# A change to a kernel

A Trainium2 kernel in Tile. Each change is traced through the code before it is run; then its result is given, and at the end why.

## The inputs

From the reference program:

~~~python
D_MODEL = 1024
BATCH = 1
SEQ = 512
DEPTH = 2
HEAD_DIM = 64
N_HEADS = D_MODEL // HEAD_DIM
MIX_WIDTH = N_HEADS * HEAD_DIM
NSA_HEADS = N_HEADS // 2
NSA_KV = 2
NSA_GROUP = NSA_HEADS // NSA_KV
FOX_HEADS = N_HEADS // 4
SB_HEADS = N_HEADS - NSA_HEADS - FOX_HEADS
ROPE_DIM = HEAD_DIM // 4
ROPE_THETA = 500000.0
CMP_LEN = 32
CMP_STRIDE = 16
CMP_HIDDEN = 2 * HEAD_DIM
SEL_LEN = 64
SEL_TOPN = 16
WINDOW = 512
FORCE_SCORE = 1.0e4
Q_BLOCK = 128
SEL_Q_BLOCK = 64
N_GROUPS = 4
EXPERTS_PER_GROUP = 8
N_EXPERTS = N_GROUPS * EXPERTS_PER_GROUP
EXPERT_TOPK = 2
D_EXPERT = D_MODEL // 2
MOE_CHUNK = 256
EPS = 1e-6
NEG = -1e30
KV_W = NSA_KV * HEAD_DIM
IN_SIZES = (NSA_HEADS * HEAD_DIM, KV_W, KV_W, KV_W, KV_W, KV_W, KV_W, NSA_HEADS * 3,
            FOX_HEADS * HEAD_DIM, FOX_HEADS * HEAD_DIM, FOX_HEADS * HEAD_DIM, FOX_HEADS,
            SB_HEADS * HEAD_DIM, SB_HEADS * HEAD_DIM, SB_HEADS * HEAD_DIM)
D_IN = sum(IN_SIZES)
_drawn_inputs = setup_inputs
def setup_inputs(seed: int = 0) -> dict:
    key = jax.random.key(seed)
    ks = jax.random.split(key, 24)
    L, D = DEPTH, D_MODEL
    def nrm(k, shape, s):
        return s * jax.random.normal(k, shape, jnp.float32)
    return {
        'x': nrm(ks[0], (BATCH, SEQ, D), 1.0),
        'c': nrm(ks[1], (BATCH, D), 1.0),
        'norm1_g': 1.0 + nrm(ks[2], (L, D), 0.02),
        'norm2_g': 1.0 + nrm(ks[3], (L, D), 0.02),
        'ada_w': nrm(ks[4], (L, D, 6 * D), 0.5 * D ** -0.5),
        'ada_b': nrm(ks[5], (L, 6 * D), 0.02),
        'w_in': nrm(ks[6], (L, D, D_IN), D ** -0.5),
        'b_forget': 2.0 + nrm(ks[7], (L, FOX_HEADS), 0.1),
        'cmp_pos_k': nrm(ks[8], (L, CMP_LEN, HEAD_DIM), 0.1),
        'cmp_w1_k': nrm(ks[9], (L, CMP_LEN * HEAD_DIM, CMP_HIDDEN), (CMP_LEN * HEAD_DIM) ** -0.5),
        'cmp_w2_k': nrm(ks[10], (L, CMP_HIDDEN, HEAD_DIM), CMP_HIDDEN ** -0.5),
        'cmp_pos_v': nrm(ks[11], (L, CMP_LEN, HEAD_DIM), 0.1),
        'cmp_w1_v': nrm(ks[12], (L, CMP_LEN * HEAD_DIM, CMP_HIDDEN), (CMP_LEN * HEAD_DIM) ** -0.5),
        'cmp_w2_v': nrm(ks[13], (L, CMP_HIDDEN, HEAD_DIM), CMP_HIDDEN ** -0.5),
        'out_norm_g': 1.0 + nrm(ks[14], (L, MIX_WIDTH), 0.02),
        'w_out': nrm(ks[15], (L, MIX_WIDTH, D), MIX_WIDTH ** -0.5),
        'router_group_w': nrm(ks[16], (L, D, N_GROUPS), D ** -0.5),
        'router_group_b': nrm(ks[17], (L, N_GROUPS), 0.01),
        'router_expert_w': nrm(ks[18], (L, D, N_EXPERTS), D ** -0.5),
        'router_expert_b': nrm(ks[19], (L, N_EXPERTS), 0.01),
        'expert_w1': nrm(ks[20], (L, N_EXPERTS, D, D_EXPERT), D ** -0.5),
        'expert_w3': nrm(ks[21], (L, N_EXPERTS, D, D_EXPERT), D ** -0.5),
        'expert_w2': nrm(ks[22], (L, N_EXPERTS, D_EXPERT, D), D_EXPERT ** -0.5),
        'final_g': 1.0 + nrm(ks[23], (D,), 0.02),
    }
def setup_inputs(seed=0):
    import zlib
    import numpy as np
    out = dict(_drawn_inputs(seed))
    spreads = {}
    factors = {'norm1_g': 4.274,
     'norm2_g': 3.572,
     'b_forget': 5.503,
     'cmp_pos_k': 8.0,
     'out_norm_g': 4.489,
     'router_group_b': 8.0,
     'router_expert_b': 7.085,
     'final_g': 2.903}
    for name, (base, spread) in spreads.items():
        noise = np.random.default_rng([zlib.crc32(name.encode()), seed]).standard_normal(out[name].shape)
        drawn = base * np.exp(spread * noise) if base else spread * noise
        out[name] = __import__('jax').numpy.asarray(drawn.astype(out[name].dtype))
    for name, factor in factors.items():
        out[name] = (out[name] * factor).astype(out[name].dtype)
    return out
~~~

## The kernel

This version passes the check below. Parts that the changes do not touch are left out, as marked.

~~~python
import math
from contextlib import ExitStack
import numpy as np
import concourse.bass as bass
import concourse.tile as tile
from concourse import mybir
from concourse.bass import ds
F32 = mybir.dt.float32
F32R = mybir.dt.float32r
BF = mybir.dt.bfloat16
I32 = mybir.dt.int32
AF = mybir.ActivationFunctionType
OP = mybir.AluOpType
AX = mybir.AxisListType.X
PSUM = bass.MemoryType.PSUM
D, S, L = 1024, 512, 2
NE, DE = 32, 512
EPS = 1e-6
NEG = -1e30
NK = D // 128
NT = S // 128
THETA = 500000.0
LOG_EXP = "natural_log_exp_and_others"
C_ID, C_SEL, C_PM, C_VALID, C_COS, C_SIN, C_CCOS, C_CSIN, C_TRI, C_IOTA, C_I16 = (
    0, 128, 129, 130, 131, 643, 1155, 1219, 1283, 1411, 1476)
C_ONE = C_TRI + 127
CF_W = 1492
B_ID, B_CAU, B_STR, B_CMP, B_LT, B_BLK, B_FOX, B_E32 = 0, 128, 256, 384, 512, 640, 768, 1280
CB_W = 1344
S_N1, S_N2, S_ON, S_RB, S_BF, S_PE, S_WR, S_W2K, S_W2V, S_ADA = (
    0, 8, 16, 24, 60, 64, 96, 384, 512, 576)
SM_W = 608
MOD = {"sh1": 0, "sc1": 1, "g1": 2, "sh2": 3, "sc2": 4, "g2": 5}
def constants():
# ... lines 35 to 39 left out
    def tables(pos):
        ang = pos.astype(np.float32)[None, :] * inv[d % 8].astype(np.float32)[:, None]
        c, s = np.cos(ang), np.sin(ang)
        c[d >= 16] = 1.0
        s[d < 8] *= -1
        s[d >= 16] = 0.0
        return c, s
    cf[:, C_COS:C_COS + 512], cf[:, C_SIN:C_SIN + 512] = tables(np.arange(512))
    end = np.tile(np.arange(32) * 16 + 31, 2)
    cf[:, C_CCOS:C_CCOS + 64], cf[:, C_CSIN:C_CSIN + 64] = tables(end)
    cf[:, C_TRI:C_TRI + 128] = p[:, None] <= p[None, :]
    cf[:, C_IOTA:C_IOTA + 65] = np.arange(65)
    cf[:, C_PM] = p % 64 + 1
    cf[::32, C_SEL] = 1.0
    cf[:, C_VALID] = p >= 31
    cf[:, C_I16:C_I16 + 16] = np.arange(16)
    cb = np.zeros((128, CB_W), np.float32)
    k = np.arange(128)
    cb[:, B_ID:B_ID + 128] = np.eye(128)
    cb[:, B_CAU:B_CAU + 128] = np.where(k[None, :] > p[:, None], NEG, 0.0)
    cb[:, B_STR:B_STR + 128] = np.where(k[None, :] >= p[:, None], NEG, 0.0)
    n = np.arange(32)
    for i in range(4):
        bad = (16 * n[None, :] + 31 > 128 * i + p[:, None]) | (n[None, :] == 31)
        cb[:, B_CMP + 32 * i:B_CMP + 32 * i + 32] = np.where(bad, NEG, 0.0)
    cb[:, B_LT:B_LT + 128] = p[:, None] < k[None, :]
    cb[:, B_BLK:B_BLK + 128] = ((p[:, None] // 64) == (k[None, :] // 64)) / 64.0
    for h in range(4):
        cb[h, B_FOX + 128 * h:B_FOX + 128 * h + 128] = 1.0
        cb[32 + h, B_FOX + 128 * h:B_FOX + 128 * h + 128] = 1.0
    e = np.arange(32)
    cb[e, B_E32 + e] = 1.0
    cb[e, B_E32 + 32 + (e ^ 1)] = 1.0
    return cf, cb
RING, RING2 = 3, 5
BUFS = {"L": 18, "W": 8, "P": 4, "o": 6, "us": 4}
SLOTS = {"ring": RING, "ring2": RING2}
ROT = [i ^ 8 if i < 16 else i for i in range(32)]
ADA = (0, 50)
UNITS = ("sb", "nsa", "fox")
class K:
    def __init__(self, ctx, tc, a, taps=None, layers=(0, 1), moe=True):
        self.ctx, self.tc, self.nc, self.a = ctx, tc, tc.nc, a
        self.taps = taps or {}
        self.layers, self.moe_on = layers, moe
        self.P = ctx.enter_context(tc.tile_pool(name="persist", bufs=1))
        self.free = {"ring": RING}
        self.pools = {"ring": ctx.enter_context(tc.tile_pool(name="ring", bufs=RING))}
        self.tiles, self.todo = {}, []
        self.pend = None
        self.flip = 0
        self.plan()
        self.run()
    def steps(self, l):
        first = l == self.layers[0]
        ada = [("ada", l, nm, c) for nm in ("g1", "sh2", "sc2", "g2") for c in range(2)]
        if first and len(self.layers) > 1:
            ada += [("ada", 1, nm, c) for nm in ("sh1", "sc1") for c in range(2)]
        st = [("ada", l, nm, c) for c in range(2) for nm in ("sc1", "sh1")] if first else []
        st += [("ln",), ("v", 2), ("qk", 6), ("qk", 7)]
        rest = self.order()
        at = [round(ADA[0] + (ADA[1] - ADA[0]) * i / len(ada)) for i in range(len(ada))]
        for i, x in enumerate(rest):
            st.append(x)
            while at and at[0] <= i:
                st.append(ada.pop(0))
                at.pop(0)
        return st + ada
    def order(self):
        nsa = lambda pr: [("nsa",)] * 8
        return ([("sb",)] * 9 + [("v", 0), ("qk", 2), ("qk", 3), ("qk", 0), ("cmp",), ("qk", 1), ("wo", (6, 7))]
                + nsa(0) + [("qk", 4)] + nsa(1) + [("qk", 5)] + nsa(2) + [("v", 1)] + nsa(3) + [("nsa",)]
                + [("fox",)] * 9 + [("wo", (0, 1)), ("router",), ("wo", (2, 3, 4)), ("wo", (5,))])
    def plan(self):
        a, t = self.a, self.todo
        for l in self.layers:
            for s in self.steps(l):
                if s[0] == "ada":
                    _, m, nm, c = s
                    col = MOD[nm] * 1024 + c * 512
                    for h in range(2):
                        src = a["ada_w"][m].rearrange("(k p) n -> p k n", p=128)[:, 4 * h:4 * h + 4, col:col + 512]
                        t.append((("ada", m, nm, c, h), src, [128, 4, 512]))
                elif s[0] == "qk":
                    t.append((("wqk", l, s[1]), a["wqk"][l, s[1]], [128, NK, 256]))
# ... lines 125 to 128 left out
                elif s[0] == "cmp":
                    for kv in "kv":
                        src = a["cmp_w1_" + kv][l].rearrange("(m p) n -> p m n", p=128)
                        t.append((("cmp", l, kv), src, [128, 16, 128]))
                elif s[0] == "wo":
                    for k in s[1]:
                        t.append((("wo", l, k), a["w_out"][l, 128 * k:128 * k + 128, :], [128, D]))
            if self.moe_on:
                for e in range(NE):
                    for h in range(2):
                        for w in ("w1", "w3"):
                            src = a["expert_" + w][l, e].rearrange("(k p) n -> p k n", p=128)[:, 4 * h:4 * h + 4, :]
                            t.append(((w, l, e, h), src, [128, 4, 512]))
                    for h in range(2):
                        src = a["expert_w2"][l, e].rearrange("(k p) n -> p k n", p=128)[:, 2 * h:2 * h + 2, :]
                        t.append((("w2", l, e, h), src, [128, 2, 1024]))
        self.next = 0
    def pump(self):
        while self.next < len(self.todo):
            key, src, shape = self.todo[self.next]
            own = key[0] in ("w1", "w2", "w3") and key[1] == self.layer
            pool = next((p for p, n in self.free.items() if n and (p == "ring" or own)), None)
            if pool is None:
                return
            self.next += 1
            self.free[pool] -= 1
            x = self.pools[pool].tile(shape, F32, name="ring_" + "_".join(map(str, key)), tag=pool, bufs=SLOTS[pool])
            self.nc.sync.dma_start(out=x, in_=src)
            self.tiles[key] = x, pool
    def get(self, *key):
        if key not in self.tiles:
            self.pump()
        return self.tiles[key][0]
    def done(self, *key):
        self.free[self.tiles.pop(key)[1]] += 1
        self.pump()
    def tap(self, name, ap):
        if name in self.taps:
            self.nc.sync.dma_start(out=self.taps[name], in_=ap)
    def ev(self, out, in_):
        self.flip ^= 1
        if self.flip:
            self.nc.scalar.copy(out, in_)
        else:
            self.nc.vector.tensor_copy(out, in_)
    def split(self, hi, lo, x, he=None, le=None):
        (he or self.nc.scalar.copy)(hi, x)
        (le or self.nc.vector).tensor_sub(lo, x, hi)
    def t4(self, tag, shape, dt, name):
        return (self.P if tag == "L" else self.M).tile(shape, dt, name=name, tag=tag, bufs=BUFS[tag])
    def bank(self, name="bank"):
        if self.nb == 8:
            tag = "up" if name == "up" else "b"
        else:
            tag = "T" if name in ("T", "Sc", "hn", "lg", "cmp_p", "cmp_q", "cmp_r") else "pj"
        return self.ps.tile([128, 512], F32, name=name, tag=tag, bufs={"b": 6, "up": 2, "T": 2, "pj": 2}[tag])
    def banks2(self, name):
        return self.ps.tile([128, 2, 512], F32, name=name, tag="S", bufs=2)
    def run(self):
# ... lines 188 to 190 left out
        self.cT = P.tile([128, NK], F32, name="cT")
        nc.gpsimd.dma_start(out=self.cT, in_=a["c"])
        self.x = P.tile([128, NT, D], F32, name="x")
        self.cf = P.tile([128, CF_W], F32, name="cf")
# ... lines 195 to 199 left out
        for l in self.layers:
            self.layer = l
            with ExitStack() as c:
                self.M = c.enter_context(self.tc.tile_pool(name=f"mix{l}", bufs=1, reuse_waits="tile"))
                self.ps = c.enter_context(self.tc.tile_pool(name=f"mps{l}", bufs=1, space=PSUM, reuse_waits="tile"))
                self.nb = 4
                self.mixer()
            if self.moe_on:
                with ExitStack() as c:
                    self.M = c.enter_context(self.tc.tile_pool(name=f"moe{l}", bufs=1, reuse_waits="tile"))
                    self.ps = c.enter_context(self.tc.tile_pool(name=f"eps{l}", bufs=1, space=PSUM, reuse_waits="tile"))
                    self.nb = 8
                    self.pools["ring2"], self.free["ring2"] = self.M, RING2
                    self.moe()
                    del self.pools["ring2"], self.free["ring2"]
        self.final()
    def consts(self):
        nc, P, a = self.nc, self.P, self.a
        self.ones_bf = P.tile([128, 128], BF, name="ones_bf")
        nc.vector.memset(self.ones_bf, 1.0)
        self.ident = self.cf[:, C_ID:C_ID + 128]
        self.eps = P.tile([128, 1], F32, name="eps")
        nc.vector.memset(self.eps, EPS)
        e = P.tile([128, NK], F32, name="silu_e")
        nc.scalar.activation(e, self.cT, AF.Exp, scale=-1.0)
        nc.vector.tensor_scalar_add(e, e, 1.0)
        nc.vector.reciprocal(e, e)
        nc.vector.tensor_mul(self.cT, self.cT, e)
    def late(self):
        nc, P, a = self.nc, self.P, self.a
        load = lambda out, in_: self.tc.keep_in_program_order(nc.gpsimd.dma_start(out=out, in_=in_))
        self.cbf = P.tile([128, B_BLK], BF, name="cbf")
        self.cr = P.tile([128, CB_W - B_BLK], F32R, name="cr")
        for o, out in ((0, self.cbf), (B_BLK, self.cr)):
            w = out.shape[1]
            cb = self.t4("L", [128, w], F32, "cb")
            load(cb, a["cb"][:, o:o + w])
            nc.vector.tensor_copy(out, cb)
# ... lines 238 to 240 left out
    def smalls(self, l, load=None):
        nc = self.nc
        load = load or nc.gpsimd.dma_start
        if l not in self.sm:
            self.sm[l] = self.P.tile([128, SM_W], F32, name=f"sm{l}")
            load(out=self.sm[l], in_=self.a["sm"][l])
            self.gr[l] = self.P.tile([128, 512], F32, name=f"gr{l}")
            for i in range(4):
                load(out=self.gr[l][32 * i:32 * i + 1, :], in_=self.a["adag"][l, i:i + 1, :])
            self.mods[l] = self.P.tile([128, 32], F32, name=f"mods{l}")
    def ada(self, l, nm, c):
        nc = self.nc
        self.ada_flush()
        s = self.M.tile([128, 512], F32, name="ada_s")
        one = self.cf[:, C_SEL:C_SEL + 1]
        if l == self.layers[0] and nm in ("sh1", "sc1"):
            p = self.bank("ada_p")
            for h in range(2):
                w = self.get("ada", l, nm, c, h)
                for j in range(4):
                    nc.tensor.matmul(p[32 * j:32 * j + 32, :], self.cT[:, 4 * h + j:4 * h + j + 1].to_broadcast([128, 32]),
                                     w[:, j, :], start=h == 0, stop=h == 1, skip_group_check=True,
                                     tile_position=(0, 32 * j))
                self.done("ada", l, nm, c, h)
            nc.scalar.copy(s, p)
# ... lines 266 to 280 left out
    def ada_flush(self):
        if self.pend:
            self.ada_sum(*self.pend)
            self.pend = None
    def ada_sum(self, l, nm, c, s, one):
        nc = self.nc
        q = self.bank("ada_q")
        if nm in ("g1", "g2"):
            i = 32 * ({"g1": 0, "g2": 2}[nm] + c)
            nc.tensor.matmul(q, one.to_broadcast([128, 128]), s, start=True, stop=True)
            r = self.gr[l][i:i + 1, :]
            nc.vector.tensor_add(r, r, q[i:i + 1, :])
            return
        i = {"sh1": 0, "sc1": 1, "sh2": 2, "sc2": 3}[nm]
        for j in range(4):
            nc.tensor.matmul(q[:, j:j + 1], s[:, 128 * j:128 * j + 128], one,
                             start=j == 0, stop=j == 3, skip_group_check=True)
        o = 8 * i + 4 * c
        m = self.mods[l][:, o:o + 4]
# ... lines 300 to 303 left out
    def gate_rows(self, l, g, out):
        for c in range(2):
            i = 32 * ({"g1": 0, "g2": 2}[g] + c)
            p = self.bank("gb_p")
            self.nc.tensor.matmul(p, self.cf[i:i + 1, C_SEL:C_SEL + 1].to_broadcast([1, 128]), self.gr[l][i:i + 1, :], start=True, stop=True,
                                  tile_position=(i, 0))
            if g == "g1":
                self.ev(out[:, 512 * c:512 * c + 512], p)
            else:
                for b in range(2):
                    self.ev(out[64 * b:64 * b + 64, b ^ c, :], p[64 * b:64 * b + 64, :])
    def rstd(self, t, junk, table=False):
        nc = self.nc
        ss = self.M.tile([128, 2], F32, name="ss", bufs=4)
        nc.scalar.activation(junk, self.x[:, t, :], AF.Square, accum_out=ss[:, 0:1])
        if table:
            self.tc.keep_in_program_order(nc.scalar.preload_act_table_set(LOG_EXP))
        nc.scalar.activation(ss[:, 1:2], ss[:, 0:1], AF.Ln, scale=1.0 / D, bias=self.eps)
        nc.scalar.activation(ss[:, 1:2], ss[:, 1:2], AF.Exp, scale=-0.5)
        return ss[:, 1:2]
    def add_to_x(self, p, t, c):
        x = self.x[:, t, 512 * c:512 * c + 512]
        self.nc.vector.tensor_add(x, x, p)
# ... lines 327 to 348 left out
    def ln1(self, l):
# ... lines 350 to 352 left out
        n1 = {}
        self.h = [self.t4("L", [128, 2, 512], F32R, f"h{k}") for k in range(NK)]
        def norm(pr):
            for t in (2 * pr, 2 * pr + 1):
                n1[t] = self.t4("P", [128, D], F32, "nrm")
                nc.vector.tensor_scalar_mul(n1[t], self.x[:, t, :], self.rstd(t, n1[t], t == 0))
        def turn(pr, kh):
# ... lines 360 to 365 left out
            for k in range(4):
                kk = 4 * kh + k
                f = self.us((128, 256))
                nc.vector.tensor_scalar(f, p[:, k, :], mods[:, 8 + kk:9 + kk], mods[:, kk:kk + 1], op0=OP.mult, op1=OP.add)
                h = self.h[kk]
                self.split(h[:, 0, r], h[:, 1, r], f, le=nc.gpsimd if k % 2 else nc.vector)
        for i in range(2):
# ... lines 373 to 378 left out
    def us(self, shape=(128, 512), dt=F32):
        return self.M.tile(list(shape), dt, name="us", bufs=BUFS["us"])
    def proj_qk(self, l, c):
        nc, M = self.nc, self.M
        w = self.get("wqk", l, c)
        kind = ("q", "q", "z", "k", "q", "k", "q", "k")[c]
        if kind == "z":
            self.Z = self.t4("L", [128, 4, 32, 8], F32, "Z")
        pre = self.banks2("pj2") if c >= 6 else None
        for s in range(2):
            parts = []
            for h in range(2):
                wh = self.t4("W", [128, 4, 128], F32R, "wh")
                wl = self.t4("W", [128, 4, 128], F32R, "wl")
                self.split(wh, wl, w[:, 4 * h:4 * h + 4, 128 * s:128 * s + 128], le=nc.gpsimd)
                parts.append((wh, wl))
# ... lines 395 to 400 left out
            if kind == "z":
                nc.scalar.copy(u.rearrange("p (q t) -> p q t", q=2), p.rearrange("p (t q) -> p q t", q=2))
                for g in range(2):
                    z = self.Z[:, 2 * s + g].rearrange("p n m -> p (n m)")
                    for q in range(2):
                        nc.sync.dma_start(out=z[64 * q:64 * q + 64], in_=u[64 * g:64 * g + 64, 256 * q:256 * q + 256])
                continue
            nc.scalar.activation(u, p, AF.Identity, scale=0.125 if kind == "q" else 1.0)
            if c < 4:
# ... lines 410 to 413 left out
                nc.vector.tensor_add(u, u, r)
            hl = self.t4("L", [128, 2, 512], F32R, f"{kind}{c}{s}")
            self.split(hl[:, 0, :], hl[:, 1, :], u)
            if kind == "q":
# ... lines 418 to 421 left out
    def proj_v(self, l, g):
        nc, M = self.nc, self.M
        W = 284 if g == 0 else 256
        if g == 0:
            v = M.tile([128, NT, W], F32, name="v0")
        else:
            v = self.t4("L", [128, NT, W], F32, f"v{g}")
        parts = []
        for h in range(2 if g == 0 else 1):
            w = self.get("wv", l, g, h)
            for j in range(0, w.shape[1], 2):
                wh = self.t4("W", [128, 2, W], F32R, "vh")
                wl = self.t4("W", [128, 2, W], F32R, "vl")
                self.split(wh, wl, w[:, j:j + 2, :], le=nc.gpsimd)
                parts.append((wh, wl))
# ... lines 437 to 452 left out
        if g == 0:
            self.gp1 = M.tile([128, NT, 24], F32, name="gp1")
# ... lines 455 to 458 left out
    def forget(self, l):
        nc, M = self.nc, self.M
        f = M.tile([128, NT, 4], F32, name="fx")
        nc.vector.tensor_add(f, self.V[0][:, :, 280:284], self.sm[l][:, None, S_BF:S_BF + 4].to_broadcast([128, NT, 4]))
        e = M.tile([128, NT, 4], F32, name="fe")
# ... lines 464 to 469 left out
        for t in range(NT):
            if t < NT - 1:
                n = 512 - 128 * (t + 1)
                nc.tensor.matmul(p[0:4, 128 * (t + 1):512], f[:, t, :], self.cf[:, C_ONE:C_ONE + 1].to_broadcast([128, n]),
                                 start=t == 0, stop=False, skip_group_check=True)
            nc.tensor.matmul(p[0:4, 128 * t:128 * t + 128], f[:, t, :], self.cf[:, C_TRI:C_TRI + 128],
                             start=False, stop=True, skip_group_check=True)
        self.fr = M.tile([128, 512], F32R, name="fr")
        nc.vector.memset(self.fr.bitcast(F32), 0.0)
# ... lines 479 to 481 left out
    def compress(self, l):
        nc, M, sm = self.nc, self.M, self.sm[l]
        X = [self.t4("L", [128, 4, 8, 32], F32, f"X{h}") for h in range(2)]
# ... lines 485 to 493 left out
        for m in range(8):
            for h in range(2):
                for c in range(4):
                    nc.tensor.matmul(p[32 * c:32 * c + 32, 0:128], X[h][:, c, m, :], w[c // 2][:, 8 * h + m, :],
                                     start=m == 0 and h == 0, stop=m == 7 and h == 1, skip_group_check=True,
                                     tile_position=(0, 32 * c))
        for kv in "kv":
            self.done("cmp", l, kv)
        e = M.tile([128, 128], F32, name="cmp_e", tag="cp", bufs=2)
# ... lines 503 to 508 left out
        h = M.tile([128, 128], F32, name="cmp_h", tag="cp", bufs=2)
# ... lines 510 to 513 left out
        r = self.bank("cmp_r")
        nc.tensor.matmul(r[:, 0:64], sm[:, S_W2K:S_W2K + 128], h[:, 0:64], start=True, stop=True)
        for g in range(2):
            nc.tensor.matmul(r[:, 64 + 64 * g:128 + 64 * g],
                             h4[:, g].rearrange("p a n -> p (a n)"),
                             sm[:, S_W2V:S_W2V + 64], start=False, stop=True, skip_group_check=True)
        u = M.tile([128, 64], F32, name="cmp_u")
        nc.scalar.copy(u, r[:, 0:64])
        self.cv = M.tile([128, 2, 64], F32, name="cv")
        nc.vector.tensor_copy(self.cv, r[:, 64:192].rearrange("p (g d) -> p g d", g=2))
        rot = M.tile([128, 64], F32, name="cmp_rot")
# ... lines 525 to 528 left out
        self.ck = M.tile([128, 2, 64], F32R, name="ck")
# ... lines 530 to 549 left out
    def transposed(self, p, i):
        pt = self.bank("T")
        n = 128 * (i + 1)
        for kt in range(i + 1):
            self.nc.tensor.transpose(pt[:, 128 * kt:128 * kt + 128], p[:, 128 * kt:128 * kt + 128], self.ident)
        o = self.M.tile([128, 512], F32, name="PT", bufs=4)
        self.ev(o[:, :n], pt[:, :n])
        return o
    def softmax(self, s, i, gate=None):
        nc, M = self.nc, self.M
        n = 128 * (i + 1)
        m = M.tile([128, 4], F32, name="sm_m", bufs=4)
        nc.vector.tensor_reduce(m[:, 0:2], s[:, :, :n], AX, OP.max, negate=True)
        p = self.t4("P", [128, 2, 512], F32, "Pm")
        for j in range(2):
            nc.scalar.activation(p[:, j, :n], s[:, j, :n], AF.Exp, bias=m[:, j:j + 1], accum_out=m[:, 2 + j:3 + j])
# ... lines 566 to 571 left out
    def units(self, us, score, out):
        pend = None
        for u in us:
            s = self.banks2("S")
            p = score(s, *u)
            if pend is not None:
                out(*pend)
            pend = (s, p) + u
            yield
        out(*pend)
    def weighted(self, s, p, i, v):
        pts = [self.transposed(p[:, b, :], i) for b in range(2)]
        for kt in range(i + 1):
            for b in range(2):
                self.nc.tensor.matmul(s[64 * b:64 * b + 64, 0, 0:128], v(kt, b), pts[b][:, 128 * kt:128 * kt + 128],
                                      start=kt == 0, stop=kt == i, skip_group_check=True, tile_position=(0, 64 * b))
        return s[:, 0, 0:128]
    def nsa(self, l):
        nc, M = self.nc, self.M
        cmp, o = {}, {}
        def score(s, pr, i, j):
            if pr % 2 == 0 and j == 0:
                cmp[i] = self.nsa_cmp(pr, i)
            self.scores(s, i, self.Q[pr // 2, pr % 2], self.Kt[3, j], B_CAU)
            g = 6 * pr + 1 + j
            return self.softmax(s, i, self.gp1[:, i, g:g + 4:3])
        def out(s, p, pr, i, j):
# ... lines 599 to 601 left out
            O = self.weighted(s, p, i, lambda kt, b: self.V[0][:, kt, 128 * j + 64 * b:128 * j + 64 * b + 64])
            if j == 0:
                for b in range(2):
                    h = 32 * (2 * (pr % 2) + b)
                    nc.tensor.matmul(O[64 * b:64 * b + 64, :], self.cv[h:h + 32, b, :], cmp[i][h:h + 32, :],
                                     start=False, stop=True, skip_group_check=True, tile_position=(h, 64 * b))
                nc.scalar.copy(c, O)
            else:
# ... lines 610 to 613 left out
    def nsa_cmp(self, pr, i):
        nc, M = self.nc, self.M
        s = self.bank("Sc")
        for b in range(2):
            q = self.Q[pr // 2, b]
            for j, (x, y) in enumerate(((0, 0), (0, 1), (1, 0))):
                nc.tensor.matmul(s[:, 64 * b:64 * b + 64], q[:, x, 128 * i:128 * i + 128], self.ck[:, y, :],
                                 start=b == 0 and j == 0, stop=False, skip_group_check=True)
        nc.tensor.matmul(s[:, :128], self.cbf[:, B_ID:B_ID + 128],
                         self.cbf[:, None, B_CMP + 32 * i:B_CMP + 32 * i + 32].to_broadcast([128, 4, 32]),
                         start=False, stop=True, skip_group_check=True)
        s3 = s[:, :128].rearrange("p (h n) -> p h n", h=4)
        m = M.tile([128, 8], F32, name="cm", bufs=2)
        nc.vector.tensor_reduce(m[:, 0:4], s3, AX, OP.max)
        p = M.tile([128, 4, 32], F32, name="cp", bufs=2)
# ... lines 629 to 638 left out
        o = M.tile([128, 128], F32, name="cpt", bufs=5)
        nc.vector.tensor_copy(o, t[:, :128])
        return o
    def pair_out(self, c):
        o = {}
        def out(s, p, pr, i):
            if i == 0:
                o[0] = self.o32()
            v = self.V[1 if c == 4 else 2]
            O = self.weighted(s, p, i, lambda kt, b: v[:, kt, 128 * pr + 64 * b:128 * pr + 64 * b + 64])
            self.nc.scalar.copy(o[0][:, 128 * i:128 * i + 128], O)
            if i == NT - 1:
                self.head_norm(o[0], c + pr)
        return out
    def fox(self, l):
        def score(s, pr, i):
            self.scores(s, i, self.Q[4, pr], self.Kt[5, pr], B_CAU, fox=2 * pr)
            return self.softmax(s, i)
        return self.units([(pr, i) for pr in range(2) for i in range(NT)], score, self.pair_out(4))
    def sb(self, l):
        nc = self.nc
        ones = self.cf[:, C_ONE:C_ONE + 1]
        def score(s, pr, i):
            n = 128 * (i + 1)
            self.scores(s, i, self.Q[6, pr], self.Kt[7, pr], B_STR)
            p = self.t4("P", [128, 2, 512], F32, "Pm")
            c = self.t4("P", [128, 2, 512], F32, "sbc")
            nc.scalar.activation(p[:, :, :n], s[:, :, :n], AF.Abs)
            nc.scalar.activation(p[:, :, :n], p[:, :, :n], AF.Exp, scale=-1.0)
# ... lines 668 to 676 left out
    def o32(self):
        return self.t4("o", [128, 512], F32, "o32")
    def head_norm(self, o, pr):
        nc, M = self.nc, self.M
        sq = M.tile([128, 512], F32, name="PT", bufs=4)
        nc.scalar.activation(sq, o, AF.Square)
        hl = self.t4("P", [128, 2, 512], F32R, "hilo")
        self.split(hl[:, 0, :], hl[:, 1, :], sq)
        p = self.bank("hn")
# ... lines 686 to 693 left out
    def out_proj(self, l, ks):
        nc = self.nc
        last = ks == (5,)
        if ks[0] == 6:
            self.gb = self.t4("L", [128, D], F32, "gb1")
            self.gate_rows(l, "g1", self.gb)
        oh, parts = {}, {}
        for k in ks:
            w = self.get("wo", l, k)
            nc.gpsimd.tensor_mul(w, w, self.gb)
            oh[k] = self.t4("L", [128, 2, 512], F32R, f"oh{k}")
            self.split(oh[k][:, 0, :], oh[k][:, 1, :], self.O[k])
        for c in range(2):
            for k in ks:
                parts[k, c] = self.t4("W", [128, 512], F32R, "woh"), self.t4("W", [128, 512], F32R, "wol")
                self.split(*parts[k, c], self.tiles["wo", l, k][0][:, 512 * c:512 * c + 512], le=nc.gpsimd)
            if not last:
# ... lines 711 to 723 left out
    def out_tile(self, t, c, oh, parts):
        nc = self.nc
        p = self.bank("po")
        for n, k in enumerate(oh):
            for i, (x, y) in enumerate(((0, 0), (1, 0), (0, 1))):
                nc.tensor.matmul(p, oh[k][:, x, 128 * t:128 * t + 128], parts[k, c][y], start=n == 0 and i == 0,
                                 stop=n == len(oh) - 1 and i == 2)
        self.add_to_x(p, t, c)
    def router(self, l):
        nc, sm, mods = self.nc, self.sm[l], self.mods[l]
        p = self.bank("rb")
        for k in range(NK):
            nc.tensor.matmul(p[:, :36], mods[:, 16 + k:17 + k].to_broadcast([128, 128]),
                             sm[:, S_WR + 36 * k:S_WR + 36 * k + 36], start=k == 0, stop=k == NK - 1)
        b = sm[:, S_RB:S_RB + 36]
        nc.vector.tensor_add(b, b, p[:, :36])
        w = sm[:, S_WR:S_WR + 288].rearrange("p (k c) -> p k c", k=NK)
        nc.vector.tensor_mul(w, w, mods[:, 24:32, None].to_broadcast([128, NK, 36]))
    def moe(self):
        l = self.layer
        self.route(l, self.lo)
        self.experts(l, self.nh, self.nl)
    def moe_in(self, t):
        nc, M, sm = self.nc, self.M, self.sm[self.layer]
        if t == 0:
            self.nh, self.nl = [], []
            self.lo = self.P.tile([128, NT, 36], F32, name="lo")
        x = self.x[:, t, :]
        nh, nl = self.t4("L", [128, D], F32R, f"nh{t}"), self.t4("L", [128, D], F32R, f"nl{t}")
        xt = self.t4("L", [128, NK, 128], F32, "xT")
        r = self.rstd(t, nh)
        p = self.banks2("xT_p")
        for h in range(2):
# ... lines 757 to 763 left out
        nc.vector.scalar_tensor_tensor(self.lo[:, t, :], p[:, :36], r, sm[:, S_RB:S_RB + 36], op0=OP.mult, op1=OP.add)
        nc.scalar.activation(nh, x, AF.Copy, scale=r)
        nc.vector.scalar_tensor_tensor(nl, x, r, nh, op0=OP.mult, op1=OP.subtract)
        self.nh.append(nh)
        self.nl.append(nl)
    def first(self, oh, d, n):
        nc = self.nc
        nc.vector.scalar_tensor_tensor(oh, d, 0.0, self.desc[:, None, :n].to_broadcast([128, NT, n]),
                                       op0=OP.is_equal, op1=OP.mult)
        c = self.M.tile([128, NT, 1], F32, name="fm", bufs=2)
        nc.vector.tensor_reduce(c, oh, AX, OP.max)
        nc.vector.tensor_tensor(oh, oh, c.to_broadcast([128, NT, n]), op=OP.is_equal)
    def less_max(self, out, x, n, m):
        self.nc.vector.tensor_reduce(m, x, AX, OP.max)
        self.nc.vector.tensor_sub(out, x, m.to_broadcast([128, NT, n]))
    def route(self, l, lo):
        nc, M, cf = self.nc, self.M, self.cf
        sc = lambda name, *shape: M.tile([128] + list(shape), F32, name=name)
# ... lines 782 to 799 left out
        sel = M.tile([128, NT, 32], BF, name="selb")
        nc.vector.tensor_add(sel, oh[0], oh[1])
        p = self.bank("rank")
        for t in range(NT):
            for u in range(t + 1):
                lhs = self.cbf[:, B_LT:B_LT + 128] if u == t else self.ones_bf
                nc.tensor.matmul(p[:, 32 * t:32 * t + 32], lhs, sel[:, u, :], start=t == 0, stop=u == t,
                                 skip_group_check=True)
        for u in range(NT):
            nc.tensor.matmul(p[:, 128:160], self.ones_bf, sel[:, u, :], start=False, stop=u == NT - 1,
                             skip_group_check=True)
        self.rank = sc("rankm", NT, 32)
        nc.vector.scalar_tensor_tensor(self.rank, p[:, :128].rearrange("p (t e) -> p t e", t=NT), 1.0, sel,
# ... lines 813 to 828 left out
    def places(self):
        nc, M = self.nc, self.M
        q = self.bank("rankT")
        for t in range(NT):
            nc.tensor.transpose(q[0:32, 128 * t:128 * t + 128], self.rank[:, t, :], self.ident)
        self.rankT = M.tile([32, 512], F32R, name="rankT")
        nc.vector.tensor_copy(self.rankT, q[0:32, :])
    def chunks(self):
        nc, M, cf, cnt = self.nc, self.M, self.cf, self.cnt
        sc = lambda name, *shape: M.tile([128] + list(shape), F32, name=name)
        thr = sc("thr", 7)
        nc.vector.tensor_scalar_mul(thr, cf[:, C_IOTA + 1:C_IOTA + 8], 64.0)
        gt = M.tile([128, 32, 7], F32, name="gt", tag="us", bufs=BUFS["us"])
        nc.vector.tensor_tensor(gt, cnt[:, :, None].to_broadcast([128, 32, 7]), thr[:, None, :].to_broadcast([128, 32, 7]),
                                op=OP.is_gt)
        ex = sc("ex", 32)
        nc.vector.tensor_reduce(ex, gt, AX, OP.add)
        end = sc("end", 32)
        one = sc("one", 32)
        nc.vector.memset(one, 1.0)
        nc.vector.tensor_tensor_scan(end, one, ex, 0.0, OP.mult, OP.add)
        le = M.tile([128, 16, 32], F32, name="le", tag="us", bufs=BUFS["us"])
        i16 = cf[:, C_I16:C_I16 + 16]
        nc.vector.tensor_tensor(le, end[:, None, :].to_broadcast([128, 16, 32]), i16[:, :, None].to_broadcast([128, 16, 32]),
                                op=OP.is_le)
        ce, cs = sc("ce", 16), sc("cs", 16)
        nc.vector.tensor_reduce(ce, le, AX, OP.add)
        nc.vector.tensor_mul(le, le, ex[:, None, :].to_broadcast([128, 16, 32]))
        nc.vector.tensor_reduce(cs, le, AX, OP.add)
        nc.vector.tensor_sub(cs, i16, cs)
        self.cbase = sc("cbase", 16)
        nc.vector.tensor_scalar(self.cbase, cs, 64.0, 65.0, op0=OP.mult, op1=OP.add)
        nc.vector.tensor_scalar_min(ce, ce, 31.0)
        self.ci = M.tile([128, 17], I32, name="ci")
        nc.vector.tensor_copy(self.ci[:, 0:16], ce)
        nc.vector.tensor_copy(self.ci[:, 16:17], end[:, 31:32])
    def experts(self, l, nh, nl):
        nc, M = self.nc, self.M
        mods = self.mods[l][:, 16:32]
        G, XE, SC, U, F, H, Y = {}, {}, {}, {}, {}, {}, {}
        def onehot(q):
            G[q] = self.t4("L", [128, NT, 4, 64], F32R, "G")
            for t in range(NT):
                nc.vector.tensor_tensor(G[q][:, t], self.rank[:, t, 4 * q:4 * q + 4, None].to_broadcast([128, 4, 64]),
                                        self.cf[:, None, C_IOTA + 1:C_IOTA + 65].to_broadcast([128, 4, 64]), op=OP.is_equal)
        def weights(q):
            p = self.bank("wc")
            for j in range(4):
                for t in range(NT):
                    nc.tensor.matmul(p[64:128, j:j + 1], G[q][:, t, j, :].bitcast(F32),
                                     self.wt[:, t, 4 * q + j:4 * q + j + 1], start=j == 0 and t == 0, stop=t == NT - 1,
                                     skip_group_check=True, tile_position=(0, 64))
            SC[q] = M.tile([128, 4], F32, name="wsc", bufs=2)
            nc.vector.memset(SC[q][0:64, :], 1.0)
            nc.vector.tensor_copy(SC[q][64:128, :], p[64:128, 0:4])
        def gather(q, i):
            if i == 0:
                XE[q] = [self.t4("L", [128, 4, 256], F32, "xeT") for _ in range(2)]
            p = self.bank("xg")
            for k in (2 * i, 2 * i + 1):
                r = p[:, 256 * (k % 2):256 * (k % 2) + 256]
                for t in range(NT):
                    for j, x in enumerate((nh, nl)):
                        nc.tensor.matmul(r, x[t][:, 128 * k:128 * k + 128], G[q][:, t].rearrange("p e s -> p (e s)"),
                                         start=t == 0 and j == 0, stop=t == NT - 1 and j == 1, skip_group_check=True)
                nc.scalar.activation(XE[q][k // 4][:, k % 4, :], r, AF.Identity, scale=mods[:, 8 + k:9 + k], bias=mods[:, k:k + 1])
        def up(e, hs=(0, 1)):
# ... lines 896 to 899 left out
            for h in hs:
                w = [self.get(x, l, e, h) for x in ("w1", "w3")]
                for kk in range(4):
                    k = 4 * h + kk
                    for b in range(2):
                        nc.tensor.matmul(p[64 * b:64 * b + 64, :], XE[q][k // 4][:, k % 4, 64 * j:64 * j + 64], w[b][:, kk, :],
                                         start=k == 0, stop=k == 7, skip_group_check=True, tile_position=(0, 64 * b))
                for x in ("w1", "w3"):
                    self.done(x, l, e, h)
            if 1 in hs:
                F[e] = M.tile([128, 512], F32, name="F", bufs=2)
                nc.scalar.activation(F[e], p, AF.Copy, scale=SC[q][:, j:j + 1])
        def act(e):
            p = self.bank("fT")
            for f in range(4):
                nc.tensor.transpose(p[:, 128 * f:128 * f + 128], F[e][:, 128 * f:128 * f + 128], self.ident)
            p3 = p.rearrange("p (f s) -> p f s", f=4)
            s = M.tile([128, 4, 64], F32, name="sil", bufs=2)
            nc.scalar.activation(s, p3[:, :, 0:64], AF.Silu)
            H[e] = M.tile([128, 4, 64], F32, name="hT", bufs=2)
            nc.vector.tensor_mul(H[e], s, p3[:, :, 64:128])
        def down(e):
            p = self.bank("down")
            pr, o = divmod(e, 2)
            if o == 0:
                Y[pr] = [self.t4("L", [128, 2, 512], F32R, nm) for nm in ("Yh", "Yl")]
            for h in range(2):
                w = self.get("w2", l, e, h)
                for ff in range(2):
                    f = 2 * h + ff
                    for b in range(2):
                        c = b ^ o
                        nc.tensor.matmul(p[64 * b:64 * b + 64, :], H[e][:, f, :], w[:, ff, 512 * c:512 * c + 512],
                                         start=f == 0, stop=f == 3, skip_group_check=True, tile_position=(0, 64 * b))
                self.done("w2", l, e, h)
            y = M.tile([128, 512], F32, name="us", bufs=BUFS["us"])
            nc.vector.tensor_mul(y, p, self.gb[:, o, :])
            for b in range(2):
                r, c = slice(64 * b, 64 * b + 64), b ^ o
                self.split(Y[pr][0][r, c, :], Y[pr][1][r, c, :], y[r, :])
        def scatter(pr):
            e = 2 * pr
            st = []
            for c in range(2):
                p = self.bank("sb")
                o = B_E32 - B_BLK + 32 * c + e
                w = M.tile([32, 2, 64], F32R, name="rsel", bufs=2)
                nc.vector.tensor_copy(w, self.cr[0:32, o:o + 2, None].to_broadcast([32, 2, 64]))
                nc.tensor.matmul(p, w.rearrange("p a b -> p (a b)"), self.rankT, start=True, stop=True)
                s = M.tile([128, 512], F32R, name="S", bufs=4)
                nc.vector.tensor_scalar(s, p, self.cf[:, C_PM:C_PM + 1], None, op0=OP.is_equal)
                st.append(s)
            for t in range(NT):
                for c in range(2):
                    p = self.bank("sc")
                    for j in range(2):
                        nc.tensor.matmul(p, st[c][:, 128 * t:128 * t + 128], Y[pr][j][:, c, :], start=j == 0, stop=j == 1)
                    self.add_to_x(p, t, c)
        onehot(0)
        for h in range(2):
            gather(0, 2 * h)
            gather(0, 2 * h + 1)
            if h:
                weights(0)
            up(0, (h,))
        for e in range(NE):
            q, j = divmod(e, 4)
            if e:
                up(e)
            if j == 0 and q < 7:
                onehot(q + 1)
            if e:
                down(e - 1)
            act(e)
            if q < 7:
                if j == 0:
                    weights(q + 1)
                gather(q + 1, j)
            if e == 0:
                self.places()
                self.gb = M.tile([128, 2, 512], F32, name="gb2")
                self.gate_rows(l, "g2", self.gb)
            if e == 3:
                self.chunks()
            if e >= 2 and e % 2 == 0:
                scatter(e // 2 - 1)
        down(NE - 1)
        scatter(NE // 2 - 1)
        self.overflow(l, nh, nl)
        self.tap("x2", self.x)
    def overflow(self, l, nh, nl):
        nc, M, a = self.nc, self.M, self.a
        mods = self.mods[l][:, 16:32]
        n = nc.values_load(self.ci[0:1, 16:17], min_val=0, max_val=15)
        with self.tc.For_i(0, n, 1) as i:
            e = nc.values_load(self.ci[0:1, ds(i, 1)], engines=[mybir.EngineType.SP, mybir.EngineType.DVE],
                               min_val=0, max_val=31)
            r = M.tile([128, NT, 2], F32, name="ov_r")
            nc.vector.tensor_scalar(r[:, :, 0:1], self.rank[:, :, ds(e, 1)], self.cbase[:, ds(i, 1)], None, op0=OP.subtract)
            nc.vector.tensor_copy(r[:, :, 1:2], self.wt[:, :, ds(e, 1)])
            G = self.t4("L", [128, NT, 2, 64], F32R, "ov_G")
            for t in range(NT):
                nc.vector.tensor_tensor(G[:, t], r[:, t, 0:1, None].to_broadcast([128, 2, 64]),
                                        self.cf[:, None, C_IOTA:C_IOTA + 64].to_broadcast([128, 2, 64]), op=OP.is_equal)
            p = self.bank("wc")
            for t in range(NT):
                nc.tensor.matmul(p[64:128, 0:1], G[:, t, 0, :].bitcast(F32), r[:, t, 1:2], start=t == 0, stop=t == NT - 1,
                                 tile_position=(0, 64))
            sc = M.tile([128, 4], F32, name="wsc", bufs=2)
            nc.vector.memset(sc[0:64, 0:1], 1.0)
            nc.vector.tensor_copy(sc[64:128, 0:1], p[64:128, 0:1])
            xe = M.tile([128, NK, 64], F32, name="ov_x", tag="F", bufs=2)
            for k in range(NK):
                p = self.bank("xg")
                for t in range(NT):
                    for j, x in enumerate((nh, nl)):
                        nc.tensor.matmul(p[:, 0:64], x[t][:, 128 * k:128 * k + 128], G[:, t, 0, :],
                                         start=t == 0 and j == 0, stop=t == NT - 1 and j == 1)
                nc.scalar.activation(xe[:, k, :], p[:, 0:64], AF.Identity, scale=mods[:, 8 + k:9 + k], bias=mods[:, k:k + 1])
            p = self.bank("up")
            for h in range(2):
                for b, x in enumerate(("expert_w1", "expert_w3")):
                    w = M.tile([128, 4, 512], F32, name="ov_w", tag="ring2", bufs=RING2)
                    src = a[x][l][ds(e, 1)].rearrange("o (k p) n -> p (o k) n", p=128)
                    nc.sync.dma_start(out=w, in_=src[:, 4 * h:4 * h + 4, :])
                    for kk in range(4):
                        k = 4 * h + kk
                        nc.tensor.matmul(p[64 * b:64 * b + 64, :], xe[:, k, :], w[:, kk, :], start=k == 0, stop=k == 7,
                                         skip_group_check=True, tile_position=(0, 64 * b))
            f = M.tile([128, 512], F32, name="F", bufs=2)
            nc.scalar.activation(f, p, AF.Copy, scale=sc[:, 0:1])
            p = self.bank("fT")
            for k in range(4):
                nc.tensor.transpose(p[:, 128 * k:128 * k + 128], f[:, 128 * k:128 * k + 128], self.ident)
            p3 = p.rearrange("p (f s) -> p f s", f=4)
            s = M.tile([128, 4, 64], F32, name="sil", bufs=2)
            nc.scalar.activation(s, p3[:, :, 0:64], AF.Silu)
            hT = M.tile([128, 4, 64], F32, name="hT", bufs=2)
            nc.vector.tensor_mul(hT, s, p3[:, :, 64:128])
            p = self.bank("down")
            for h in range(2):
                w = M.tile([128, 2, 1024], F32, name="ov_w", tag="ring2", bufs=RING2)
                src = a["expert_w2"][l][ds(e, 1)].rearrange("o (k p) n -> p (o k) n", p=128)
                nc.sync.dma_start(out=w, in_=src[:, 2 * h:2 * h + 2, :])
                for ff in range(2):
                    k = 2 * h + ff
                    for b in range(2):
                        nc.tensor.matmul(p[64 * b:64 * b + 64, :], hT[:, k, :], w[:, ff, 512 * b:512 * b + 512],
                                         start=k == 0, stop=k == 3, skip_group_check=True, tile_position=(0, 64 * b))
            y = M.tile([128, 512], F32, name="ov_y", tag="F", bufs=2)
            nc.vector.tensor_mul(y, p, self.gb[:, 0, :])
            p = self.bank("ST")
            for t in range(NT):
                nc.tensor.transpose(p[:, 128 * t:128 * t + 128], G[:, t].rearrange("p a s -> p (a s)").bitcast(F32), self.ident)
            st = M.tile([128, 512], F32, name="ov_st", tag="us", bufs=BUFS["us"])
            nc.vector.tensor_copy(st, p)
            for t in range(NT):
                for c in range(2):
                    r = slice(64 * c, 64 * c + 64)
                    p = self.bank("sc")
                    nc.tensor.matmul(p, st[r, 128 * t:128 * t + 128], y[r, :], start=True, stop=True, tile_position=(64 * c, 0))
                    self.add_to_x(p, t, c)
    def final(self):
        nc = self.nc
        with self.tc.tile_pool(name="fin", bufs=1, reuse_waits="tile") as self.M:
            fg = self.M.tile([128, D], F32, name="fg")
            nc.gpsimd.dma_start(out=fg, in_=self.a["fg"])
            for t in range(NT):
                o = self.M.tile([128, D], F32, name="fo", bufs=4)
                r = self.rstd(t, o, t == 0)
                nc.vector.scalar_tensor_tensor(o, self.x[:, t, :], r, fg, op0=OP.mult, op1=OP.mult)
                nc.sync.dma_start(out=self.a["out"][128 * t:128 * t + 128, :], in_=o)
def layout(i):
    g = {k: np.asarray(v) for k, v in i.items()}
    cf, cb = constants()
    r = {"x": g["x"].reshape(S, D), "c": np.ascontiguousarray(g["c"].reshape(NK, 128).T), "cf": cf, "cb": cb}
    for n in ("ada_w", "expert_w1", "expert_w3", "expert_w2", "cmp_w1_k", "cmp_w1_v"):
        r[n] = g[n]
    w = g["w_in"].reshape(L, NK, 128, -1)
    o = np.cumsum([0, 512, 128, 128, 128, 128, 128, 128, 24, 256, 256, 256, 4, 256, 256, 256])
    qa, kc, vc, ks, vs, kw, vw, ga, qb, kb, vb, fb, qc, kcc, vcc = [w[..., o[j]:o[j + 1]] for j in range(15)]
    pairs = lambda v, ax: np.ascontiguousarray(np.swapaxes(
        v.reshape(v.shape[:ax] + (2, 4, v.shape[ax] // 8) + v.shape[ax + 1:]), ax, ax + 1)).reshape(v.shape)
    qa, ga = pairs(qa, 3), pairs(ga, 3)
    r["w_out"] = np.concatenate([pairs(g["w_out"][:, :512], 1), g["w_out"][:, 512:]], axis=1)
    on = np.concatenate([pairs(g["out_norm_g"][:, :512], 1), g["out_norm_g"][:, 512:]], axis=1)
    qk = np.concatenate([qa, kc, vc, ks, kw, qb, kb, qc, kcc], axis=-1)
    r["wqk"] = np.ascontiguousarray(qk.reshape(L, NK, 128, 8, 256).transpose(0, 3, 2, 1, 4))
# ... lines 1088 to 1106 left out
def kernel(**inputs):
# ... lines 1108 to 1111 left out
    for name, v in layout(inputs).items():
        arrays["in_" + name] = v
        args[name] = nc.dram_tensor("in_" + name, v.shape, F32, kind="ExternalInput").ap()
    args["out"] = nc.dram_tensor("out_x", (S, D), F32, kind="ExternalOutput").ap()
# ... lines 1116 to 1120 left out
~~~

## The check

Each version is built for the chip and then run in the instruction-level simulator with its race detector on. The run must end, and the outputs must be finite and agree with the reference within bounds. A version can fail by a data race, a semaphore race, a deadlock, NaN or inf, wrong values, a read of memory that it has not written, or a refusal by the build. The simulator fills memory that was never written with NaN and refuses most reads of bytes that still belong to an earlier tile. Tile gives a tile its slot at its first write; tiles of one tag take their slots in the order in which the code first writes them, while other ready work may be reordered; a deadlock over slots is found when the kernel is built. The race detector takes semaphore waits and drains, with what follows from them, as order. Queue order serves between TensorE's matmuls and transposes, except in the row-tile case below; on another engine it does not order a compute instruction's write after an earlier compute instruction's read, whatever the distance. It also counts as data races, when nothing orders them, two engines on one PSUM bank and 32-partition quadrant, reads included; two matmuls from different row tiles of one tiling mode into one bank and quadrant; and two Pool instructions in which different Q7 cores both read or both write the same 16 partitions, the cores being counted from each operand's start partition. A wait on an engine's compute instruction covers its earlier compute instructions. Most reads of SBUF or PSUM bytes last written under another tensor's name are refused, padding included.

## Change 1, to the kernel above

~~~diff
--- before.py
+++ after.py
@@ -76,6 +76,7 @@
 SLOTS = {"ring": RING, "ring2": RING2}
 ROT = [i ^ 8 if i < 16 else i for i in range(32)]
 ADA = (0, 50)
+OV = 28
 UNITS = ("sb", "nsa", "fox")
 class K:
     def __init__(self, ctx, tc, a, taps=None, layers=(0, 1), moe=True):
@@ -983,9 +984,10 @@
                 self.chunks()
             if e >= 2 and e % 2 == 0:
                 scatter(e // 2 - 1)
+            if e == OV:
+                self.overflow(l, nh, nl)
         down(NE - 1)
         scatter(NE // 2 - 1)
-        self.overflow(l, nh, nl)
         self.tap("x2", self.x)
     def overflow(self, l, nh, nl):
         nc, M, a = self.nc, self.M, self.a
@@ -997,7 +999,7 @@
             r = M.tile([128, NT, 2], F32, name="ov_r")
             nc.vector.tensor_scalar(r[:, :, 0:1], self.rank[:, :, ds(e, 1)], self.cbase[:, ds(i, 1)], None, op0=OP.subtract)
             nc.vector.tensor_copy(r[:, :, 1:2], self.wt[:, :, ds(e, 1)])
-            G = self.t4("L", [128, NT, 2, 64], F32R, "ov_G")
+            G = M.tile([128, NT, 2, 64], F32R, name="ov_G", tag="S", bufs=4)
             for t in range(NT):
                 nc.vector.tensor_tensor(G[:, t], r[:, t, 0:1, None].to_broadcast([128, 2, 64]),
                                         self.cf[:, None, C_IOTA:C_IOTA + 64].to_broadcast([128, 2, 64]), op=OP.is_equal)
@@ -1017,13 +1019,13 @@
                                          start=t == 0 and j == 0, stop=t == NT - 1 and j == 1)
                 nc.scalar.activation(xe[:, k, :], p[:, 0:64], AF.Identity, scale=mods[:, 8 + k:9 + k], bias=mods[:, k:k + 1])
             p = self.bank("up")
-            for h in range(2):
+            for h in range(4):
                 for b, x in enumerate(("expert_w1", "expert_w3")):
-                    w = M.tile([128, 4, 512], F32, name="ov_w", tag="ring2", bufs=RING2)
+                    w = self.t4("L", [128, 2, 512], F32, "ov_w")
                     src = a[x][l][ds(e, 1)].rearrange("o (k p) n -> p (o k) n", p=128)
-                    nc.sync.dma_start(out=w, in_=src[:, 4 * h:4 * h + 4, :])
-                    for kk in range(4):
-                        k = 4 * h + kk
+                    nc.sync.dma_start(out=w, in_=src[:, 2 * h:2 * h + 2, :])
+                    for kk in range(2):
+                        k = 2 * h + kk
                         nc.tensor.matmul(p[64 * b:64 * b + 64, :], xe[:, k, :], w[:, kk, :], start=k == 0, stop=k == 7,
                                          skip_group_check=True, tile_position=(0, 64 * b))
             f = M.tile([128, 512], F32, name="F", bufs=2)
@@ -1037,15 +1039,13 @@
             hT = M.tile([128, 4, 64], F32, name="hT", bufs=2)
             nc.vector.tensor_mul(hT, s, p3[:, :, 64:128])
             p = self.bank("down")
-            for h in range(2):
-                w = M.tile([128, 2, 1024], F32, name="ov_w", tag="ring2", bufs=RING2)
+            for k in range(4):
+                w = self.t4("L", [128, 1, D], F32, "ov_w")
                 src = a["expert_w2"][l][ds(e, 1)].rearrange("o (k p) n -> p (o k) n", p=128)
-                nc.sync.dma_start(out=w, in_=src[:, 2 * h:2 * h + 2, :])
-                for ff in range(2):
-                    k = 2 * h + ff
-                    for b in range(2):
-                        nc.tensor.matmul(p[64 * b:64 * b + 64, :], hT[:, k, :], w[:, ff, 512 * b:512 * b + 512],
-                                         start=k == 0, stop=k == 3, skip_group_check=True, tile_position=(0, 64 * b))
+                nc.sync.dma_start(out=w, in_=src[:, k:k + 1, :])
+                for b in range(2):
+                    nc.tensor.matmul(p[64 * b:64 * b + 64, :], hT[:, k, :], w[:, 0, 512 * b:512 * b + 512],
+                                     start=k == 0, stop=k == 3, skip_group_check=True, tile_position=(0, 64 * b))
             y = M.tile([128, 512], F32, name="ov_y", tag="F", bufs=2)
             nc.vector.tensor_mul(y, p, self.gb[:, 0, :])
             p = self.bank("ST")
~~~

### Trace

1. Hunks in order.
- `OV = 28`: a new constant, an index of the expert loop.
- In `experts`: `self.overflow` moves from after `scatter(15)` into the trip `e == 28`. A dynamic `For_i` now stands between trips 28 and 29, and every tile alive across it holds its slot.
- `ov_G` [128,4,2,64] F32R moves from tag "L" (pool P, 18 slots) to tag "S" (pool M, 4 slots).
- Up weights: 8 tiles [128,2,512] on tag "L" instead of 4 tiles [128,4,512] on "ring2"; `k = 2*h + kk`.
- Down weights: 4 tiles [128,1,1024] on tag "L" instead of 2 tiles on "ring2".

2. State at the loop entry. Trip 28 has q = 7, j = 0. It runs `up(28)`, `down(27)`, `act(28)`, `scatter(13)`, then `overflow`. With `q < 7` false there is no `onehot`, `weights` or `gather`. After the loop come `up(29..31)`, `down(28..31)`, `act(29..31)`, `scatter(14)` and `scatter(15)`. The lines at the head of `up` (896 to 899), all of `mixer` and parts of `moe_in` and `route` are left out and are not guessed at.

3. Tag "L", 18 slots: do enough remain inside the loop? Alive across the loop are `nh[0..3]` and `nl[0..3]` (8 tiles, read in the body), and `XE[7]` (2 tiles, read by `up(29..31)`). `G[7]` was last read by `gather(7, 3)` in trip 27 and `weights(7)` in trip 24. `Y[13]` is last read by `scatter(13)`, before the loop. `Y[14]` is first made in `down(28)`, in trip 29. That is 10 held and 8 free by the printed lines. The body makes 8 + 4 = 12 `ov_w` tiles, each read by its matmuls and then dead. The first 8 take the free slots. The ninth needs the first released, which takes the `h = 0, b = 0` matmuls; these need `xe` and the "up" bank, neither of which waits on an "L" slot. No cycle forms, even with fewer free slots than counted.

4. "L" slot size: [128,2,512] fp32 is 4096 bytes per partition, and [128,1,1024] fp32 is 4096 bytes. `nh` [128,1024] F32R already has 4096. The tag does not grow.

5. Tag "S" in pool M. `name="S", bufs=4` in `scatter` is [128,512] F32R, 2048 bytes; the passing code already relies on a name serving as tag, since `name="F"` and `tag="F"` share two slots. `ov_G` is 4·2·64·4 = 2048 bytes, so the size is unchanged and `bufs=4` agrees. The two `st` tiles of `scatter(13)` are last read before the loop, so all 4 slots can be had. `ov_G` is written whole by `tensor_tensor(G[:, t], ...)` for t = 0..3 before any matmul or transpose reads it.

6. Tags with two slots. Does a tile held across the loop starve the body?
- "F": `F[28]` is last read by the transposes in `act(28)`, so both slots are free. The body takes `xe`, then `f`, then `y`. `y` needs `xe` released, which happens with the up matmuls, before `f` is written.
- "hT": `H[28]` is read by `down(28)` after the loop and holds one slot. `H[27]` died in `down(27)`. The body's single `hT` takes the other slot and is dead by the end of the trip.
- "wsc": `SC[7]` is read by `up(29..31)` and holds one slot. `SC[6]` was last read in `up(27)`. The body's `sc` takes the free one.
- "sil": the tile of `act(28)` is dead after its `tensor_mul`. "us": the `y` of `down(27)` is dead after its splits, which leaves four slots for `ov_st`.

7. PSUM. The "up" tag has 2 slots; the bank of `up(28)` is read once by `activation(F[e], p, ...)` in the same call, so it is dead at entry. The "b" banks of `down(27)`, `act(28)` and `scatter(13)` are each evacuated in their own function. Nothing in PSUM crosses the loop.

8. The weight ring. `done` in `up(28)` and `down(27)` calls `pump`, so up to 3 "ring" and 5 "ring2" tiles are loaded before the loop and read after it: the two `w2` halves of expert 28, four tiles of expert 29, and so on. All five "ring2" slots may thus be held, and the body no longer asks for one: both `tag="ring2"` lines are gone. `pump` allocates only while `self.free` has a count, so each of those loads takes a slot whose last reader stands before the loop. The body calls neither `get` nor `done`, so the counts are untouched.

9. Accumulation in the up bank. The sequence is h=0,b=0: k=0,1 on partitions 0..63; h=0,b=1: k=0,1 on 64..127; h=1: k=2,3; h=2: k=4,5; h=3: k=6,7. `start=k == 0` fires once per half. The Trainium skill, "PSUM — Partial Sum Buffer", states that a first matmul clears the written-bits only on the quadrants it writes within its bank. The start of b=1 covers quadrants 2 and 3 and leaves the open group on quadrants 0 and 1 adding. Source slice `2h:2h+2` of `p (o k) n` with `w[:, kk, :]` gives row block k = 2h+kk, matching `xe[:, k, :]`; the last is `6:8` of 8.

10. Down bank. k = 0..3, source `k:k+1` of 4 row blocks, shape [128,1,1024], equal to the tile. `w[:, 0, 512b:512b+512]` meets `hT[:, k, :]`. The starts at k=0 fall on disjoint quadrants for b=0 and b=1. Both have row position 0, so they are column tiles, ordered on the TensorE queue.

11. Moved reads. `self.ci` and `self.cbase` are written by `chunks()` in trip 3, `self.gb` by `gate_rows` in trip 0, `self.rank` and `self.wt` before `experts`. All precede trip 28. The gather reads `nh` and `nl`, not `self.x`, so the partly updated `self.x` does not enter the result. The body only adds to `self.x` through `add_to_x`; the order of additions against `scatter(14)` and `scatter(15)` changes rounding alone. These adds are on the tracked tile `x`, on VectorE.

12. Slot reuse and new neighbours. The 12 loads on the SP queue write "L" slots under the name `ov_w`, each tile whole, before its matmuls read it. After the loop `Y[14]` takes "L" slots and is written in all four (r, c) parts by `down(28)` and `down(29)` before `scatter(14)`. The index `e` is loaded for SP and DVE, which are the engines that use `ds(e, 1)`. If the loop runs zero trips, later tiles only write over those slots. The loop's back edge is a drain and barrier; no wait is removed with the old call site, as `tap` and `final` depend on `x` itself.

13. Forecast. No printed line gives a slot cycle, an unwritten read or a wrong index. The riskiest new accesses are the body's `hT` and `sc`, each with one free slot beside `H[28]` and `SC[7]`; `down(e - 1)` in trip 28 and `up(27)` release the other slots before the loop. Next comes the ninth `ov_w` on tag "L", closed by step 3. A remaining doubt is a slot deadlock from an unprinted holder of "L". The version is expected to pass.

Verdict before the run: it passes the check (chance of passing: 77 in 100).

### Result

The version deadlocked.

~~~text
DeadlockException: Deadlock detected!
Tile rsel_7834 (needed by I-7835, InstTensorCopy from kernel.py::948) is waiting for a slot of tag 'rsel' (without tag= or offset=, a tile's tag is its name) of pool 'moe0' (bufs=2); all of that tag's slots are held by rsel_7724, rsel_7730.
Tile ov_w_7518 (needed by I-7397, BassTileLoopBlock from kernel.py::996) is waiting for a slot of tag 'L' of pool 'persist' (bufs=18); only 10 of that tag's slots are held (by nh0_4072, nh1_4112, nh2_4152, nh3_4182, nl0_4073, nl1_4113, nl2_4153, nl3_4183, xeT_6949, xeT_6950), but this control-flow block can't start until as many are free as its body uses.
Tile ring_w1_0_30_0_7620 (needed by I-7621, InstDMACopy from kernel.py::157) is waiting for a slot of tag 'ring2' of pool 'moe0' (bufs=5); all of that tag's slots are held by ring_w1_0_29_0_7293, ring_w1_0_29_1_7305, ring_w2_0_28_0_7242, ring_w2_0_28_1_7248, ring_w3_0_29_0_7295.
Tile ring_w3_0_30_1_7634 (needed by I-7635, InstDMACopy from kernel.py::157) is waiting for a slot of tag 'ring' of pool 'ring' (bufs=3); all of that tag's slots are held by ring_w2_0_29_0_7316, ring_w2_0_29_1_7322, ring_w3_0_29_1_7307.
If the tiles on a line above must be live at the same time, raise bufs= for their tag or give some of them another tag.
  line 1116, in kernel: with tile.TileContext(nc) as tc, ExitStack() as ctx:
~~~

## Trying a fix

Step 3 names the ninth `ov_w` on tag "L" and lets it wait for a release inside the body. The message confirms its 10 holders (eight `nh`/`nl`, two `xeT`) but refuses the block: 8 slots are free, fewer than the body's 8 + 4 `ov_w` tiles, and the block can't start until as many are free as its body uses.

~~~diff
--- before.py
+++ after.py
@@ -1020,7 +1020,8 @@
                 nc.scalar.activation(xe[:, k, :], p[:, 0:64], AF.Identity, scale=mods[:, 8 + k:9 + k], bias=mods[:, k:k + 1])
             p = self.bank("up")
+            wu = [self.t4("L", [128, 2, 512], F32, "ov_w") for _ in range(4)]
             for h in range(4):
                 for b, x in enumerate(("expert_w1", "expert_w3")):
-                    w = self.t4("L", [128, 2, 512], F32, "ov_w")
+                    w = wu[2 * (h % 2) + b]
                     src = a[x][l][ds(e, 1)].rearrange("o (k p) n -> p (o k) n", p=128)
                     nc.sync.dma_start(out=w, in_=src[:, 2 * h:2 * h + 2, :])
@@ -1040,6 +1041,7 @@
             nc.vector.tensor_mul(hT, s, p3[:, :, 64:128])
             p = self.bank("down")
+            wd = [self.t4("L", [128, 1, D], F32, "ov_w") for _ in range(2)]
             for k in range(4):
-                w = self.t4("L", [128, 1, D], F32, "ov_w")
+                w = wd[k % 2]
                 src = a["expert_w2"][l][ds(e, 1)].rearrange("o (k p) n -> p (o k) n", p=128)
                 nc.sync.dma_start(out=w, in_=src[:, k:k + 1, :])
~~~

The body now makes 4 + 2 = 6 `ov_w` tiles against 8 free slots, so the block can start; the waits for `rsel`, "ring" and "ring2" stand behind it and should clear. The new risk is that a load rewrites a tile after its matmuls, which Tile orders as a tracked write after reads. "wsc" and "hT" each need one slot and have one free. A fault hidden behind the deadlock remains possible. Chance of passing: 85 in 100.

The patched version passed the check.

The run confirms that the block gets its slots with 6 `ov_w` tiles and that nothing hidden behind the deadlock fails the check; the patched version was not run on a chip. It does not show the exact need of the failing body. The patch cures the fault and keeps the moved loop and its loads on tag "L". Its price is reuse within a trip: the fifth load of the up weights rewrites `wu[0]` and the third load of the down weights rewrites `wd[0]`, and each waits for the matmuls on the load before it in that tile. The two hunks were not tested apart.

## Why change 1 failed

The message gives the rule: a control-flow block "can't start until as many are free as its body uses". A release inside the body therefore cannot make up a shortfall at its entry, and the two `xeT` tiles are released only behind the loop.

In the kernel before the change, the loop ran after the last expert, with the weights on a free "ring2" and only `ov_G` on "L".

On a chip. The build stops while the instructions are being ordered, so no program exists and nothing reaches a chip.

The trace in hindsight. Step 3 went wrong. Its counts of held and free slots hold, but it then says "The first 8 take the free slots. The ninth needs the first released" and closes with "No cycle forms, even with fewer free slots than counted." This assumed without checking that tiles made inside `For_i` are granted slots one at a time, as in unrolled code. Step 1 had already noted that every tile alive across the loop holds its slot.

Step 13 repeats the error ("closed by step 3") and places its doubt on "an unprinted holder of "L"", which the message does not show. Its first worry, `hT` and `sc` with one free slot each, is no fault: the patched version leaves those lines alone and passes. Step 8's held ring tiles match the message.

To carry over. When a Tile dynamic loop is moved into the middle of other work, or its body gets more tiles of a shared tag, compare per tag the new tiles that the body makes (at most `bufs`) with the slots free at loop entry. Do not count on releases inside the body to cover a shortfall when the other slots are held across the loop.
